# A change to a kernel

A Trainium2 kernel in raw Bass. Each change is traced through the code before it is run; then its result is given, and at the end why.

## The inputs

From the reference program:

~~~python
D_MODEL = 1024
BATCH = 1
SEQ = 512
DEPTH = 1
GRID_W = 64
CTX_LEN = 256
N_HEADS_NA = 8
HEAD_DIM_NA = 64
WIN_H = 8
WIN_W = 16
NA_QCOLS = 16
NA_KCOLS = 32
N_HEADS_MLA = 8
MLA_Q_RANK = 768
MLA_KV_RANK = 256
MLA_NOPE_DIM = 64
MLA_ROPE_DIM = 32
MLA_V_DIM = 64
D_FF = 2816
ROPE_BASE = 10000.0
RMS_EPS = 1e-6
ATTN_QBLOCK = 128
N_MOD = 9
HALF_STEP = 0.5
NA_WIDTH = N_HEADS_NA * HEAD_DIM_NA
MLA_QK_DIM = MLA_NOPE_DIM + MLA_ROPE_DIM
IN_SPLITS = (NA_WIDTH, 2 * NA_WIDTH, 3 * NA_WIDTH, 3 * NA_WIDTH + MLA_Q_RANK,
             3 * NA_WIDTH + MLA_Q_RANK + MLA_KV_RANK,
             3 * NA_WIDTH + MLA_Q_RANK + MLA_KV_RANK + MLA_ROPE_DIM)
IN_COLS = IN_SPLITS[-1] + 2 * D_MODEL
PLE_DIM = 256
ML_HEADS = 4
ML_DQK = 128
ML_DV = 256
ML_CONV = 4
ML_CHUNK = 64
SW_Q_HEADS = 16
SW_KV_HEADS = 4
SW_HEAD_DIM = 64
SW_WINDOW = 128
D_FF_2 = 4 * D_MODEL
EPS = 1e-6
ML_QK_W = ML_HEADS * ML_DQK
ML_V_W = ML_HEADS * ML_DV
SW_Q_W = SW_Q_HEADS * SW_HEAD_DIM
def setup_inputs(seed=0):
    out = dict(first_inputs(seed))
    for name, value in second_inputs(seed + 1).items():
        if name != "x":
            out[name + "_2"] = value
    return out
def setup_inputs(seed=0):
    import zlib
    import numpy as np
    out = dict(_drawn_inputs(seed))
    spreads = {}
    factors = {'norm_g': 4.601,
     'b_gate': 3.954,
     'g_q_lora': 8.0,
     'g_kv_lora': 8.0,
     'rpb': 8.0,
     'mlstm_norm_g_2': 4.099,
     'sinks_2': 36.306,
     'norm_ple_g_2': 35.088}
    for name, (base, spread) in spreads.items():
        noise = np.random.default_rng([zlib.crc32(name.encode()), seed]).standard_normal(out[name].shape)
        drawn = base * np.exp(spread * noise) if base else spread * noise
        out[name] = jnp.asarray(drawn.astype(out[name].dtype))
    for name, factor in factors.items():
        out[name] = (out[name] * factor).astype(out[name].dtype)
    return out
~~~

## The kernel

This version passes the check below. Parts that the changes do not touch are left out, as marked.

~~~python
from contextlib import ExitStack
import numpy as np
import concourse.bass as bass
from concourse import mybir
F32 = mybir.dt.float32
ALU = mybir.AluOpType
ACT = mybir.ActivationFunctionType
AX = mybir.AxisListType
P = 128
D = 1024
KC = D // P
S = 512
# ... lines 13 to 21 left out
ML_Q_RANK, ML_KV_RANK, NOPE, ROPE, V_D = 768, 256, 64, 32, 64
# ... lines 23 to 30 left out
RING = 4
UNIT = 16 * P
# ... lines 33 to 70 left out
HALF = S // 2
THIRDS = T // 2
PHASE = 8
# ... lines 74 to 110 left out
V_DOWN2 = [_downs(DOWN2, 0, 4, True)]
V_UP2.update(_ups(UP2, 16, FF))
V_DOWN2 += [_downs(DOWN2, 1, 4, False), _downs(DOWN2, 2, 3, False)]
# ... lines 114 to 118 left out
V_UP3 = _ups(UP3, 1, 8)
V_DOWN3 = [_downs(DOWN3, 0, 4, False)]
V_UP3.update(_ups(UP3, 8, 12))
V_DOWN3.append(_downs(DOWN3, 1, 4, False))
# ... lines 123 to 128 stand in the diff
TOTALS_2 = [TOTALS_1[-1] + 6 + 4 * n for n in (0, 4, 8, 11)]
TOTALS_M = [TOTALS_2[-1] + 4 * n for n in (1, 2, 3)]
# ... lines 131 to 136 stand in the diff
    places, r = {}, 2
    for v in range(V_FFN1):
        n = 2 if v in V_UP1.values() or v in V_DOWN1[0] else 0 if v in V_DOWN1[3] else 1
        places[v] = range(r, r + n)
        r += n
    return places, r
def copied_upto(v):
    return sum(1 for u in range(v + 1) if FAST[u][2])
ROWS_OF, N_ROWS = _row_places()
def _places(columns):
    at, out = 0, {}
# ... lines 148 to 157 left out
BOTH = [(0, S, 0), (S, T, 1)]
CONTEXT = [(S, T, 1)]
HALVES = [(0, S // 2, 0), (S // 2, S, 0)]
# ... lines 161 to 163 left out
SCALE1, SCALE2, SCALE3, GATE1, GATE2, GATE3 = range(6)
# ... lines 165 to 167 left out
def build(nc, xT, cB, w_ada, params, consts, weights, rpb, pT, out):
    with ExitStack() as ctx:
# ... lines 170 to 175 left out
        bank = ctx.enter_context(nc.psum_tensor("banks", [P, 8, 512], F32))
        x_t = sb("residual", KC * T)
        h_t = sb("normed", KC * T)
        big = sb("big", 20736)
        ring = sb("weight_ring", RING * UNIT)
# ... lines 181 to 194 left out
        X = view(x_t, 0, KC, T)
        H = view(h_t, 0, KC, T)
# ... lines 197 to 209 left out
        def con(name, i, n, rows=P):
            return cst[0:rows, CONST[name] + i:CONST[name] + i + n]
        ident, ones = con("ident", 0, P), con("ones", 0, P)
# ... lines 213 to 241 left out
        HR = [view(big, 0, PHASE, S), view(big, 4096, PHASE, S)]
# ... lines 243 to 249 left out
        def row_sum(buffer, rows, i, p, n=1):
# ... lines 251 to 271 left out
            if buffer == 2 and i == 0:
                t, at = (bias_t, 10 * HALF) if p < 2 else (bm_t, 0)
            elif buffer == 1 and i == 3:
# ... lines 275 to 278 left out
                return t[:, at + p % 2 * HALF:at + (p % 2 + n) * HALF].rearrange("p (k t) -> p k t", k=n)
            block = (HT + [TH])[buffer][:, i - 1, :]
            return block[:, p * HALF:(p + n) * HALF].rearrange("p (k t) -> p k t", k=n)
        Y1, Y2 = H[:, :, S:S + HALF], X[:, :, S:S + HALF]
        SQA, SQB = sq_t[:, 0:2 * S], tmp_t[:, 0:2 * S]
# ... lines 284 to 289 stand in the diff
                else:
                    t, at = (big, 19328 + i * kp * P) if i < 2 else (bm_t, 0) if i == 2 else (cst, 2 * P + 4 * THIRDS)
            elif v < V_LATER:
                t, at = big, 15616 + v % 2 * UNIT + i * kp * P
            elif v < V_FFN2 and (v - V_LATER) % 2 == 0:
                t, at = (big, 19712) if i < 2 else (p_sb, 0)
                at += i % 2 * kp * P
            elif v < V_FFN2:
                t, at = big, 13312 + i * kp * P
            elif V_BEFORE2 <= v < V_FFN3:
                t, at = big, 4096 + v % 2 * UNIT + i * kp * P
            else:
                t, at = big, 16384 + v % 2 * UNIT + i * kp * P
            return t[:, at:at + kp * P]
        def tmps(v):
            s = v % 2
            if v < V_FFN1:
                t = (sq_t, tmp_t)[s]
                return [t[:, i * THIRDS:(i + 1) * THIRDS] for i in range(4)] + [rs[:, s * THIRDS:(s + 1) * THIRDS]]
            if v < V_LATER:
                return [sq_t[:, (3 * s + i) * HALF:(3 * s + i + 1) * HALF] for i in range(3)] + [None, None]
            if v < V_FFN2:
                return MERGE1_TMPS[3 * s:3 * s + 3] + [None, None]
            if V_BEFORE2 <= v < V_FFN3:
                return MERGE2_TMPS[3 * s:3 * s + 3] + [None, None]
            return [bias_t[:, (5 * s + i) * HALF:(5 * s + i + 1) * HALF] for i in range(5)]
# ... lines 316 to 328 left out
        unit_begun = sem("unit_begun")
# ... lines 330 to 333 left out
        dve_c, act_c = sem("dve_chain"), sem("act_chain")
        def stages(count, name, *signals):
            shared = {s: sem(f"{name}_{s}") for s in signals}
            return [dict(shared, base=i * KC, turn=i) for i in range(count)]
# ... lines 338 to 350 left out
        late = st("norm_late", "xnew", "sq", "sq_used", "root", "ready", "y_root")
        nmix = [dict(late, base=i * KC, turn=i, scaled_before=i * KC) for i in range(2)]
# ... lines 353 to 357 left out
        ana = st("att_na", "s", "bias", "max", "exp", "inverse", "norm", "t", "tc", "pv", "oc")
        amla = st("att_mla", "s", "max", "exp", "norm", "t", "tc", "pv", "oc")
        asw = st("att_sw", "s", "biased", "max", "norm", "t", "tc", "pv", "oc")
        lora = st("lora", "sq", "sq_used", "root", "normed")
        gen = st("mla_gen", "kr", "kr_roped", "q", "qc", "rot4", "rot", "q_roped", "k", "kc", "v", "vc")
        mrg1, mrg2 = stages(2, "merge", "gate", "free")
        ple = st("ple", "done", "gate", "free")
        conv = st("conv", "raw", "mixed", "ready")
        prj2 = st("proj2", "done", "act", "dve")
        gate = st("gates", "pre", "exp", "lf", "soft", "rows", "cols", "ready")
        ml = st("mlstm", "bcast", "minus_m", "diag", "e", "s", "w", "used", "acc", "num", "sq", "ssq", "total", "root", "head")
        og = st("ogate", "done", "act", "gate", "free")
        sums, sums_c, prod = sem("weight_sums"), sem("weight_sums_chain"), sem("fast_products")
# ... lines 371 to 383 stand in the diff
            at = 5 * FIRST2 * HALF + f * S
            return bias_t[:, at:at + S]
        OUT1_BANK = ((6, 7), (3 * (1 - FIRST2), 3 * (1 - FIRST2) + 1))
        OUT1_SUM, NB_SUM = 3 * FIRST2 + 2, 3 * (1 - FIRST2) + 2
# ... lines 388 to 393 left out
        def grid_cols(rows, first):
            return rows.rearrange("p (r w) -> p r w", w=GRID_W)[:, :, first:first + K_COLS]
# ... lines 396 to 422 left out
        def slot(n, at=0, k=UNIT):
            base = (n % RING) * UNIT + at
            return ring[:, base:base + k]
        def zones(v):
            return [bank[:, 3 * (v % 2) + i, 0:half_of(v)] for i in range(3)]
# ... lines 428 to 431 left out
        def _(sp):
            def claim(n, i=0):
                if n + (0 if isinstance(i, int) else RING) >= RING:
                    sp.wait_ge(unit_begun, i * RING + (n - RING + 2))
            def load(n, unit, i, floats):
# ... lines 437 to 439 left out
                sp.dma_start(slot(n, 0, floats), src[:, 0:floats]).then_inc(landed[n % RING], 16)
# ... lines 441 to 447 left out
            for name, part, first_unit, count, floats in STREAM:
# ... lines 449 to 454 left out
                if count // RING >= 2:
                    whole = count // RING
                    first = 1 if n < RING else 0
# ... lines 458 to 473 left out
        def _(pe):
            def begin(n, i=0):
                pe.wait_ge(landed[n % RING], i * 16 + 16 * (n // RING + 1))
# ... lines 477 to 481 left out
            def sum_squares(g, k, parts, banks, count=KC):
                pe.wait_ge(g["sq"], g["base"] + k + 1)
                for (a, b, _), n in zip(parts, banks):
                    last = nc.tensor.matmul(bank[:, n, 0:b - a], ones, SQ[:, k % 2, a:b],
                                            start=(k == 0), stop=(k == count - 1))
                return last
            def turn_over(count, rows, at=7, width=S):
                for _ in range(count):
                    nc.tensor.matmul(bank[:, at, 0:width], rows[:, 0:P], rows[:, 0:width], start=True, stop=True)
            def norm_sums(g, parts, banks=(6, 5), between=None):
                for k in range(KC):
                    sum_squares(g, k, parts, banks).then_inc(g["sq_used"], 1)
                    if between is not None and k < KC - 1:
                        turn_over(1, between, 7, P)
            def sums_between(g, parts, k):
                for j in SQUARES_AFTER.get(k, ()):
                    sum_squares(g, j, parts, (5,)).then_inc(g["sq_used"], 1)
            def out_halves(name, g, rhs, banks, free, before, merged, between):
                first = SEQ[name]
# ... lines 501 to 518 left out
            def fast(v, rows, buffer, totals=None, freed=None, lead=None, late=None):
                n, kp = unit_of(v)
                za, zb, zc = zones(v)
                w = [weight_sum(v, i, kp) for i in range(4)]
                def raw(m, j):
                    if v in V_VM:
                        return lambda p: slot(n, (2 * p + j) * 256 + m * P, P)
                    return lambda p: slot(n, (m * 2 * kp + 2 * p + j) * P, P)
                def total(i):
                    return lambda p: w[i][:, p * P:(p + 1) * P]
                def rows_raw(j, l):
                    return lambda p: rows[:, 2 * p + j, l * half_of(v):(l + 1) * half_of(v)]
                def rows_total(i):
                    return lambda p: row_sum(buffer, rows, i, p)[:, 0, :]
                def product(z, stationary, moving, opens, begins=False):
                    if v in V_VM:
                        for q in range(2):
                            for p in range(kp):
                                last = nc.tensor.matmul(z[:, q * P:(q + 1) * P], moving(p)[:, q * P:(q + 1) * P],
                                                        stationary(p), start=opens and p == 0 and q == 0,
                                                        stop=p == kp - 1, skip_group_check=True)
                                if begins and p == 0 and q == 0:
                                    last.then_inc(unit_begun, 1)
                        return last.then_inc(prod, 1)
                    for p in range(kp):
                        last = nc.tensor.matmul(z, stationary(p), moving(p),
                                                start=opens and p == 0, stop=p == kp - 1, skip_group_check=True)
                        if begins and p == 0:
                            last.then_inc(unit_begun, 1)
                    return last.then_inc(prod, 1)
                begin(n)
                if v >= 2:
                    pe.wait_ge(c11, copied_upto(v - 2))
                    pe.wait_ge(took, 5 * (v - 1))
                if freed is not None:
                    pe.wait_ge(hid, freed)
# ... lines 555 to 557 left out
                pe.wait_ge(sums, v + 1)
                if totals is not None:
                    pe.wait_ge(hts, totals)
                product(zb, total(1), rows_total(1), True)
                if late is not None:
                    late()
                product(zc, total(0), rows_total(0), True)
                pe.wait_ge(took, 5 * v + 1)
                product(zb, total(2), rows_total(2), False)
                pe.wait_ge(snap, v + 1)
                product(za, raw(0, 1), rows_raw(1, 0), False)
                pe.wait_ge(took, 5 * v + 2)
# ... lines 570 to 575 stand in the diff
                    fast(units["branch", order[0], o], rows_first, buffer, totals[1])
                    fast(units["gate", order[1], o], H, 3)
                    fast(units["branch", order[1], o], rows_second, buffer + 1, totals[2])
            def first_up(n, s, passes):
                begin(n)
                for i, (ready, before, (a, b, _)) in enumerate(passes):
                    for k in range(KC):
                        pe.wait_ge(ready, before + k + 1)
                        for w in range(2):
                            last = mm(bank[:, 3 * s + w, a:b], slot(n, (w * KC + k) * P, P), H[:, k, a:b], k == 0,
# ... lines 586 to 590 left out
            def fast_down(vs, i, hidden, totals):
                pe.wait_ge(hid, hidden)
                for v in vs:
                    fast(v, HR[i % 2], i % 2, totals)
            def squares_total(g):
                pe.wait_ge(g["added"], 2 * g["turn"] + 2)
                nc.tensor.matmul(bank[:, 6, :], ones, SQA[:, 0:S], start=True, stop=False)
                nc.tensor.matmul(bank[:, 6, :], ones, SQA[:, S:2 * S], start=False, stop=False)
                pe.wait_ge(g["done"], 4 * g["turn"] + 4)
                nc.tensor.matmul(bank[:, 6, :], ones, SQB[:, 0:S], start=False, stop=False)
                nc.tensor.matmul(bank[:, 6, :], ones, SQB[:, S:2 * S], start=False, stop=True).then_inc(g["used"], 1)
            def squares_of_both(g):
                def total(rows, part, at, first):
                    a, b, _ = BOTH[part]
                    for k in range(2):
                        last = nc.tensor.matmul(bank[:, at, 0:b - a], ones, rows[:, k * T + a:k * T + b],
                                                start=first and k == 0, stop=not first and k == 1)
                    return last
                pe.wait_ge(g["added"], 2 * g["turn"] + 2)
# ... lines 610 to 612 left out
                pe.wait_ge(g["done"], 4 * g["turn"] + 4)
                total(SQB1, 0, 6, False).then_inc(g["used"], 1)
                total(SQB1, 1, 7, False).then_inc(g["used"], 1)
            def added_sums(g, parts, banks, added):
# ... lines 617 to 619 left out
                pe.wait_ge(g["sq"], g["base"] + KC)
# ... lines 621 to 623 left out
            still = con("cos", 0, S)
            def transposed(at, rows):
                return nc.tensor.transpose(at, rows, ident)
            def attention(g, units, scores, pieces, turn, values, s_freed, t_banks, o_banks, per_out, together,
                          between=None):
# ... lines 629 to 632 left out
                for i in range(units + 3):
# ... lines 634 to 639 left out
                    if 2 <= i < units + 2:
                        u = i - 2
                        pe.wait_ge(g["norm"], u + 1)
# ... lines 643 to 656 left out
            def first_three(g, n, ready):
                def part(units, c, ks):
                    a, b, _ = BOTH[c]
                    for k in ks:
                        if units[0] == 0:
                            pe.wait_ge(ready, c * KC + k + 1)
                        for f in units:
                            for w in range(2):
                                at = first_bank(f, c, w)
                                ins = nc.tensor.matmul(bank[:, at[0], at[1]:at[1] + b - a],
                                                       slot(n + f, (w * KC + k) * P, P), H[:, k, a:b],
                                                       start=k == 0 and (c == 0 or w == 0), stop=k == KC - 1,
                                                       skip_group_check=True)
# ... lines 670 to 774 left out
            nc.tensor.matmul(bank[:, 5, 0:CTX], ones, SQ[:, 0, S:T], start=True, stop=True).then_inc(lora["sq_used"], 1)
# ... lines 776 to 870 left out
            for t in range(NA_HEADS // 2):
                if t >= 2:
                    pe.wait_ge(gen["kc"], t - 1)
                for k in range(KVR):
                    for at, a, b in ((2 * (t % 2), 0, S), (2 * (t % 2) + 1, S, T)):
                        for e in range(2):
                            last = mm(bank[64 * e:64 * e + NOPE, at, 0:b - a],
                                      slot(n, ((2 * t + e) * KVR + k) * NOPE, NOPE), CKV[:, k, a:b], k == 0, k == KVR - 1)
                            if (t, k, a, e) == (0, 0, 0, 0):
                                last.then_inc(unit_begun, 2)
# ... lines 881 to 914 left out
            def beside_out1(o):
                if o == 0:
                    pe.wait_ge(out1["sq_used"], KC - 1)
                    pe.wait_ge(out1["sq"], KC)
# ... lines 919 to 925 left out
            for i, (x, y, _) in enumerate(HALVES):
                for k in range(KC):
# ... lines 928 to 938 left out
                    if i == 0:
                        for j in SQUARES_LATER.get(k, ()):
                            pe.wait_ge(nb["sq"], KC + j + 1)
                            nc.tensor.matmul(bank[:, NB_SUM, 0:HALF], ones, NB_SQ[:, j, :], start=(j == 0),
                                             stop=(j == KC - 1)).then_inc(nb["sq_used"], 1)
            fast_up([V_UP2[f] for f in range(2, 16)], 1, TOTALS_2[0])
# ... lines 945 to 955 stand in the diff
            for i, (x, y, _) in enumerate(HALVES):
                for k in range(KC):
                    pe.wait_ge(nmix[i]["ready"], nmix[i]["scaled_before"] + k + 1)
                    for b in range(4):
                        last = mm(bank[:, b, x:y], slot(n + b // 2, (b % 2 * KC + k) * P, P), H[:, k, x:y], k == 0,
# ... lines 961 to 968 stand in the diff
                    begin(n)
                for k in range(KC):
                    last = mm(bank[:, b, :], slot(n, (b % 2 * KC + k) * P, P), H[:, k, 0:S], k == 0, k == KC - 1,
                              b % 2 == 0 and k == 0)
                last.then_inc(conv["raw"], 1)
            for b in PROJ2:
                n = SEQ["k_sw"] + b // 2
                if b % 2 == 0:
                    begin(n)
# ... lines 978 to 1004 left out
            pe.wait_ge(c11, copied_upto(V_QSW[3]))
            pe.wait_ge(took, 5 * (V_QSW[3] + 1))
# ... lines 1007 to 1175 left out
        def _(act):
# ... lines 1177 to 1183 left out
            def norm_squares(g, parts):
                (a, b, _), = parts
                for k in range(KC):
                    act.wait_ge(g["xnew"], g["base"] + k + 1)
                    if k >= 2:
                        act.wait_ge(g["sq_used"], g["base"] + k - 1)
                    A(SQ[:, k % 2, a:b], X[:, k, a:b], ACT.Square).then_inc(g["sq"], 1)
# ... lines 1191 to 1203 left out
            def halves_root(n, signal):
                inverse_roots(HALVES, [(n, a) for a, _, _ in HALVES], signal, D)
            def norm(g, parts, shift, banks=(6, 5)):
                act.wait_ge(g["sq_used"], g["base"] + KC)
                root(g, parts, banks, g["root"], D)
                if shift is not None:
                    for k in range(KC):
                        for c, (a, b, col) in enumerate(parts):
                            act.wait_ge(g["scaled"], g["base"] + len(parts) * k + c + 1)
                            A(H[:, k, a:b], H[:, k, a:b], ACT.Identity,
                              bias=MODS[:, shift * KC + k, col:col + 1]).then_inc(g["ready"], 1)
            def post_norm(g, prev, parts):
                act.wait_ge(prev["sq_used"], prev["base"] + KC)
                root(g, parts, (4, 5), g["y_root"], D)
                norm_squares(g, parts)
# ... lines 1219 to 1232 left out
            def half_root(n, i, signal):
                inverse_roots(HALVES[i:i + 1], [(n, HALVES[i][0])], signal, D)
            def nb_squares(i, ks):
                x, y, _ = HALVES[i]
# ... lines 1237 to 1245 left out
            def fast_snap(v):
                s1 = tmps(v)[0]
# ... lines 1248 to 1259 left out
            def up2_units(vs):
                for v in vs:
                    u2, g1 = tmps(v)[1], tmps(v)[4]
# ... lines 1263 to 1277 left out
            def last_down(v0, rows, g):
                for m in range(4):
                    fast_snap(v0 + m)
                    if m >= 1:
                        squares(v0, m - 1, rows, g)
                squares(v0, 3, rows, g)
            def squares(v0, m, rows, g):
# ... lines 1285 to 1345 left out
            def ups1(ts):
                for t in ts:
                    v = V_UP1[t]
                    u2, g1 = tmps(v)[1], tmps(v)[4]
# ... lines 1350 to 1424 left out
            for v in range(0, 10, 2):
                act.wait_ge(vt["done"], v + 1)
                A(VN[:, v, :], bank[:, VT_BANK[v % 4], :], ACT.Copy).then_inc(vt["act"], 1)
                if v in (2, 4):
                    A(SQ[:, v // 2 - 1, :], CKV[:, v // 2 - 1, :], ACT.Square).then_inc(lora["sq"], 1)
# ... lines 1430 to 1434 left out
            for i in range(NA_HEADS * N_BLK + 1):
# ... lines 1436 to 1439 left out
                if i >= 1:
                    u = i - 1
                    act.wait_ge(ana["inverse"], u + 1)
                    A(NA_ROWS[:, u % 6, :], NA_ROWS[:, u % 6, :], ACT.Copy,
                      scale=stat_col(u, 3)).then_inc(ana["norm"], 1)
# ... lines 1445 to 1447 left out
            A(KR[NOPE:QK_D, S:T], bank[NOPE:QK_D, 7, 0:CTX], ACT.Copy).then_inc(proj["act"], 1)
            for i in range(6):
                act.wait_ge(gen["q"], i + 1)
                if i % 3 == 2:
                    A(Q_ROPE[:, i // 3, :], bank[:, 6, :], ACT.Copy, scale=QK_D ** -0.5).then_inc(gen["qc"], 1)
# ... lines 1453 to 1501 left out
            root(nbs[1], HALVES[1:2], (NB_SUM,), nb["root"], D)
# ... lines 1503 to 1505 left out
            for m, v in enumerate(V_DOWN2[0]):
                fast_snap(v)
                act.wait_ge(prod, 7 * v + 5)
                A(Y1[:, 2 * m, :], zones(v)[0], ACT.Copy).then_inc(c11, 1)
            up2_units([V_UP2[f] for f in range(16, FF)])
# ... lines 1511 to 1522 stand in the diff
            logs_and_exps()
            act.wait_ge(prj2["done"], 1)
            for q in range(4):
                last = A(KS[64 * (q // 2):64 * (q // 2) + 64, q % 2, :],
                         bank[64 * (q % 2):64 * (q % 2) + 64, PROJ2_BANK[0], :], ACT.Copy, scale=SW_D ** -0.5)
            last.then_inc(prj2["act"], 1)
            act.wait_ge(prj2["done"], 3)
            A(VS[:, 0:2, :], bank[:, PROJ2_BANK[2], :].rearrange("p (t n) -> p t n", t=2),
              ACT.Copy).then_inc(prj2["act"], 1)
            for m, v in enumerate(V_VM):
                fast_snap(v)
                act.wait_ge(prod, 7 * v + 5)
                A(value_rows(m, 0, 0), like(value_rows(m, 0, 0), zones(v)[0]), ACT.Copy).then_inc(c11, 1)
            for m, v in enumerate(V_QSW):
                fast_snap(v)
                act.wait_ge(prod, 7 * v + 5)
                A(QS[:, 2 * m, 0:HALF], zones(v)[0], ACT.Copy).then_inc(c11, 1)
# ... lines 1540 to 1546 left out
            def og_rows(b):
                act.wait_ge(og["done"], b + 1)
                A(OG[b], bank[:, OG_BANK[b], :], ACT.Copy).then_inc(og["act"], 1)
# ... lines 1550 to 1557 left out
            A(ROWS[0:4, 5, :], ROWS[0:4, 5, :], ACT.Ln, bias=con("ones", 0, 1, 4)).then_inc(gate["soft"], 1)
            def minus_maxima(h):
                act.wait_ge(ml["bcast"], 2 * h + 1)
                A(MINUS_M[h % 2], bank[:, 0, :], ACT.Copy, scale=-1.0).then_inc(ml["minus_m"], 1)
# ... lines 1562 to 1574 left out
            for h in range(X_HEADS):
# ... lines 1576 to 1581 left out
                act.wait_ge(ml["used"], 4 * h + 4)
# ... lines 1583 to 1585 left out
                for v in range(2):
                    act.wait_ge(ml["num"], 2 * h + v + 1)
                    A(NUM_SQ[:, v, :], YA[:, 2 * h + v, :], ACT.Square).then_inc(ml["sq"], 1)
# ... lines 1589 to 1592 left out
                act.wait_ge(ml["total"], h + 1)
# ... lines 1594 to 1609 left out
            def nmlp_square(i, o):
# ... lines 1611 to 1614 left out
                A(SQ[:, o % 2, x:y], X[:, o, x:y], ACT.Square).then_inc(g["sq"], 1)
            def nmlp_root(i):
                act.wait_ge(late["sq_used"], nmlp[i]["base"] + KC)
                half_root(6, i, late["root"])
            def embedded(o):
                act.wait_ge(ple["done"], o + 1)
                A(EMB[:, o, :], bank[:, EMB_BANK[o], :], ACT.Copy).then_inc(ple["gate"], 1)
# ... lines 1622 to 1638 left out
            up3_units(range(8, 12), 2)
            for v in V_DOWN3[1]:
                fast_snap(v)
            up3_units(range(12, 16), 3)
            for v in V_DOWN3[2]:
                fast_snap(v)
            last_down(V_DOWN3[3][0], X, sq3)
            act.wait_ge(sq3["used"], 4)
            root(nple, LAT, (6,), nple["root"], D)
            for o in range(KC + 1):
                if o < KC:
                    act.wait_ge(ple["done"], o + 5)
                    if o >= 2:
                        act.wait_ge(nfin["xnew"], nfin["base"] + o - 1)
                    A(TMP5[:, o % 2, :], bank[:, 2 * (o % 2), :], ACT.Sigmoid).then_inc(ple["gate"], 1)
                    if o == KC - 1:
                        logs_and_exps()
                if o >= 1:
# ... lines 1657 to 1660 left out
                    A(SQ[:, k % 2, 0:S], X[:, k, 0:S], ACT.Square).then_inc(nfin["sq"], 1)
            norm(nfin, LAT, None)
        @block.vector
        def _(dve):
            V = nc.vector
            chain = [0]
            def link(ins):
                chain[0] += 1
                ins.then_inc(dve_c, 1)
                dve.wait_ge(dve_c, chain[0])
            def mark(ins):
                chain[0] += 1
                ins.then_inc(dve_c, 1)
                return chain[0]
            def norm(g, parts, scale, shifted):
                dve.wait_ge(g["root"], g["turn"] + len(parts))
                for k in range(KC):
                    for a, b, col in parts:
                        V.scalar_tensor_tensor(H[:, k, a:b], X[:, k, a:b], scale(k, col), rs[:, a:b], ALU.mult,
                                               ALU.mult).then_inc(g["scaled"] if shifted else g["ready"], 1)
            def post_norm(g, parts, gate_row):
                post_root(g, parts)
                post_add(g, parts, gate_row)
            def post_root(g, parts):
                dve.wait_ge(g["y_root"], g["turn"] + len(parts))
            def post_add(g, parts, gate_row):
                marks = {}
                for k in range(KC + 1):
                    if k < KC:
                        if k >= 2:
                            dve.wait_ge(g["xnew"], g["base"] + len(parts) * (k - 1))
                        for a, b, col in parts:
                            marks[k, col] = mark(V.scalar_tensor_tensor(
                                TMP[:, k % 2, a:b], H[:, k, a:b], COEF[:, gate_row, k, col:col + 1], rs[:, a:b],
                                ALU.mult, ALU.mult))
                    if k >= 1:
                        for a, b, col in parts:
                            dve.wait_ge(dve_c, marks[k - 1, col])
                            V.tensor_tensor(X[:, k - 1, a:b], X[:, k - 1, a:b], TMP[:, (k - 1) % 2, a:b],
                                            ALU.add).then_inc(g["xnew"], 1)
# ... lines 1701 to 1712 left out
            def product(g, f, j, parts):
                def hid(a, b):
                    return HID[:, f, a:b] if isinstance(f, int) else \
                        HID[:, bass.ds(f, 1), a:b].rearrange("p o t -> p (o t)")
                n = len(parts)
                dve.wait_ge(g["act"], n * f + 1)
                if n == 2:
                    V.tensor_tensor(hid(0, S), TMP[:, j, 0:S], bank[:, 7 if isinstance(f, int) and f == 2 else 3 * j + 1, :],
                                    ALU.mult)
                    dve.wait_ge(g["act"], n * f + 2)
                    V.tensor_tensor(hid(S, T), TMP[:, j, S:T], bank[:, 3 * j + 2, CTX:2 * CTX],
                                    ALU.mult).then_inc(g["free"], 1)
                else:
                    V.tensor_tensor(hid(0, S), TMP[:, j, 0:S], bank[:, 3 * j + 1, :], ALU.mult).then_inc(g["free"], 1)
            row_sums_done = [0]
            def row_sums_of(buffer, rows, groups, which):
                half = THIRDS if buffer in (9, 10, 11) else HALF
                def raw(j, l, p, n):
                    return rows[:, 2 * p + j:2 * (p + n):2, l * half:(l + 1) * half]
                def each(i, a, b):
                    for p, n in groups(i):
                        V.tensor_tensor(row_sum(buffer, rows, i, p, n), a(p, n), b(p, n),
                                        ALU.subtract).then_inc(hts, 1)
                        row_sums_done[0] += 1
                    return row_sums_done[0]
                def total(i):
                    return lambda p, n: row_sum(buffer, rows, i, p, n)
# ... lines 1740 to 1758 left out
            def fast_heads(v, last22, pair=None, within=None):
                s1, u2, u3, _, _ = tmps(v)
                _, zb, zc = zones(v)
# ... lines 1762 to 1789 left out
            def first_up3(s):
                for w in range(2):
                    dst = HR[0][:, w, :]
                    dve.wait_ge(first_act, 3 + w)
                    ins = V.tensor_tensor(dst, dst, bank[:, 3 * s + w, :], ALU.mult)
# ... lines 1795 to 1797 left out
            def up2_unit(v, f):
                _, u2, u3, x22, g1 = tmps(v)
# ... lines 1800 to 1827 left out
            def down_add(v, o, old1, old2, new1, new2, hidden=None, pair=None, within=None):
                _, u2, u3, x22, _ = tmps(v)
                if hidden is not None:
                    dve.wait_ge(hid, hidden)
                fast_heads(v, x22, pair, within)
                link(V.tensor_tensor(u2, u2, old2[:, o, :], ALU.add))
                mark(V.tensor_tensor(new2[:, o + 1, :], x22, old2[:, o + 1, :], ALU.add))
                dve.wait_ge(prod, 7 * v + 5)
                mark(V.tensor_tensor(new1[:, o, :], zones(v)[0], old1[:, o, :], ALU.add))
                fast_c21(v, u3)
                dve.wait_ge(took, 5 * v + 4)
                mark(V.tensor_tensor(new1[:, o + 1, :], u3, old1[:, o + 1, :], ALU.add))
                fast_c12(v, new2[:, o, :])
            def squares_within(g, m, a, b):
                def add():
                    dve.wait_ge(g["done"], 4 * g["turn"] + m)
                    V.tensor_tensor(a, a, b, ALU.add).then_inc(g["added"], 1)
                return [lambda: None, add] if m >= 2 else None
# ... lines 1846 to 1849 left out
                    V.tensor_copy(added, rows).then_inc(g["sq_used"], 1)
                else:
                    dve.wait_ge(g["sq_used"], g["base"] + o)
                    V.tensor_tensor(added, added, rows, ALU.add).then_inc(g["sq_used"], 1)
# ... lines 1854 to 1856 left out
            def residual_add(i, o):
                x, y, _ = HALVES[i]
# ... lines 1859 to 1863 left out
            def half_square_added(g, i, o):
                x, y, _ = HALVES[i]
# ... lines 1866 to 1868 left out
                    V.tensor_copy(TMP[:, 0, x:y], SQ[:, o % 2, x:y]).then_inc(g["sq_used"], 1)
                else:
                    dve.wait_ge(g["sq_used"], g["base"] + o)
                    V.tensor_tensor(TMP[:, 0, x:y], TMP[:, 0, x:y], SQ[:, o % 2, x:y], ALU.add).then_inc(g["sq_used"], 1)
# ... lines 1873 to 1944 left out
            def shifted_rows(c):
                a, b, _ = BOTH[c]
# ... lines 1947 to 1984 left out
            def up1_units(ts, pairs):
                for t in ts:
                    v = V_UP1[t]
                    _, u2, u3, x22, g1 = tmps(v)
# ... lines 1989 to 2020 left out
            for m, v in enumerate(V_DOWN1[3]):
                down_add(v, 2 * m, Y1F, Y2F, H[:, :, 0:THIRDS], H[:, :, THIRDS:T],
                         within=squares_within(sq1, m, SQA1, SQB1))
# ... lines 2024 to 2058 left out
                            V.tensor_copy(LORA_SUM, LORA_SQ[:, 0, :]).then_inc(lora["sq_used"], 1)
                        else:
                            dve.wait_ge(lora["sq_used"], k)
                            V.tensor_tensor(LORA_SUM, LORA_SUM, LORA_SQ[:, k % 2, :], ALU.add).then_inc(lora["sq_used"], 1)
# ... lines 2063 to 2072 left out
                    V.tensor_tensor(SQ[:, 0, :], SQ[:, 0, :], SQ[:, 1, :], ALU.add).then_inc(lora["sq_used"], 1)
# ... lines 2074 to 2151 left out
            def mla_normalise(u):
                dve.wait_ge(amla["exp"], u + 1)
                link(V.reciprocal(stat_col(u, 3), stat_col(u, 2)))
                V.tensor_scalar(PM[:, u % 3, :], PM[:, u % 3, :], stat_col(u, 3), None, ALU.mult).then_inc(amla["norm"], 1)
# ... lines 2156 to 2170 left out
            post_norm(nbs[1], HALVES[1:2], GATE2)
# ... lines 2172 to 2176 left out
                up2_unit(V_UP2[f], f)
            for m, v in enumerate(V_DOWN2[0]):
                down2_first(v, 2 * m)
            for f in range(16, FF):
# ... lines 2181 to 2192 stand in the diff
                if b >= 2:
                    dve.wait_ge(conv["ready"], b - 1)
                acc = TMP5[:, b % 2, :]
                link(V.tensor_scalar(acc, bank[:, b, :], par("conv", 4 * b + 3), None, ALU.mult))
                for back in range(1, 4):
                    ins = V.scalar_tensor_tensor(acc[:, back:S], bank[:, b, 0:S - back],
# ... lines 2199 to 2202 left out
            dve.wait_ge(late["ready"], 2 * KC)
# ... lines 2204 to 2241 left out
            def gate_sums():
                dve.wait_ge(dve_c, chain[0])
# ... lines 2244 to 2248 left out
            def sw_normalise(u):
# ... lines 2250 to 2258 left out
                ins.then_inc(asw["norm"], 1)
# ... lines 2260 to 2274 left out
            V.tensor_tensor(ROWS[32:36, 4, :], ROWS[0:4, 3, :], ROWS[0:4, 5, :], ALU.add).then_inc(gate["rows"], 1)
# ... lines 2276 to 2302 left out
            for h in range(X_HEADS):
                ml_weights(h, 2)
                ml_weights(h, 3)
                dve.wait_ge(ml["used"], 4 * h + 4)
# ... lines 2307 to 2316 left out
                V.tensor_tensor(SQ5[:, 2, :], bank[:, 1, :], SQ5[:, 2, :], ALU.add).then_inc(ml["total"], 1)
                dve.wait_ge(ml["root"], h + 1)
                dve.wait_ge(ml["num"], 2 * h + 2)
                for v in range(2):
                    ins = V.scalar_tensor_tensor(YA[:, 2 * h + v, :], YA[:, 2 * h + v, :], par("mlstm_g", 2 * h + v),
# ... lines 2322 to 2343 left out
            dve.wait_ge(late["ready"], 4 * KC)
# ... lines 2345 to 2366 left out
        def _(pool):
# ... lines 2368 to 2381 left out
            def weight_sums(v):
                n, kp = unit_of(v)
                if v in V_VM:
                    a11, a12, a21, a22 = (slot(n).rearrange("p (k j m c) -> p k j m c", j=2, m=2, c=P)[:, :, j, m, :]
                                          for m in range(2) for j in range(2))
                else:
                    a11, a12, a21, a22 = (slot(n, m * 2 * kp * P, 2 * kp * P)
                                          .rearrange("p (k j c) -> p k j c", j=2, c=P)[:, :, j, :]
                                          for m in range(2) for j in range(2))
# ... lines 2391 to 2397 stand in the diff
                pool.wait_ge(sums_c, 2 * v + 1)
                T(w[1], a22, w[2], ALU.subtract).then_inc(sums_c, 1)
                pool.wait_ge(sums_c, 2 * v + 2)
                T(w[3], a12, w[1], ALU.subtract).then_inc(sums, 1)
# ... lines 2402 to 2411 left out
            pool.wait_ge(prod, 7 * V_FFN1)
# ... lines 2413 to 2436 left out
            pool.wait_ge(ml["used"], 4 * X_HEADS)
# ... lines 2438 to 2448 left out
def _weights(i):
# ... lines 2450 to 2480 left out
    between = np.zeros((D, 28), np.float32)
# ... lines 2482 to 2511 left out
def _consts():
# ... lines 2513 to 2517 left out
    half = ROPE // 4
# ... lines 2519 to 2523 left out
        at = NOPE + axis * 2 * half
# ... lines 2525 to 2575 left out
~~~

## The check

Each version is built for the chip and then run in the instruction-level simulator with its race detector on. The run must end, and the outputs must be finite and agree with the reference within bounds. A version can fail by a data race, a semaphore race, a deadlock, NaN or inf, wrong values, a read of memory that it has not written, or a refusal by the build. The simulator fills memory that was never written with NaN and refuses most reads of bytes that still belong to an earlier tile.

## Change 1, to the kernel above

~~~diff
--- before.py
+++ after.py
@@ -123,6 +123,11 @@
 V_UP3.update(_ups(UP3, 12, 16))
 V_DOWN3 += [_downs(DOWN3, 2, 4, False), _downs(DOWN3, 3, 4, False)]
 V_END = len(FAST)
+HALVED = V_DOWN2[2]
+HALVED_ORDER = [("first", 0), ("sum1", 0), ("c11", 0), ("sum2", 0), ("first", 1), ("c21", 0), ("sum1", 1), ("c11", 1),
+                ("sum2", 1), ("first", 2), ("c21", 1), ("sum1", 2), ("c11", 2), ("sum2", 2), ("first", 3), ("c21", 2),
+                ("sum1", 3), ("c11", 3), ("sum2", 3), ("c22", 0), ("c21", 3), ("c22", 1), ("c22", 2), ("c22", 3),
+                ("c12", 0), ("c12", 1), ("c12", 2), ("c12", 3)]
 TOTALS_F = [4 + 4 * n for n in (0, 3, 6, 9, 11)]
 TOTALS_P = TOTALS_F[-1] + 6
 TOTALS_1 = [TOTALS_P + 4 * n for n in (1, 2, 3)]
@@ -131,6 +136,12 @@
 TOTALS_3 = [TOTALS_M[-1] + 6 + 4 * n for n in (0, 4, 8, 12, 16)]
 def unit_of(v):
     return FAST[v][0:2]
+def halved_product(name, m):
+    return 7 * HALVED[0] + HALVED_ORDER.index((name, m)) + 1
+def halved_taken(name, m):
+    at = 3 * m + ("sum1", "sum2", "c21").index(name) if name[0] == "s" or name == "c21" else \
+        12 + m + 4 * ("c22", "c12").index(name)
+    return 5 * HALVED[0] + at + 1
 def half_of(v):
     return THIRDS if v < V_FFN1 else HALF
 def _row_places():
@@ -284,6 +295,9 @@
         Y1F, Y2F = X[:, :, 0:THIRDS], X[:, :, THIRDS:T]
         SQA1, SQB1 = big[:, 0:2 * T], big[:, 2 * T:4 * T]
         def weight_sum(v, i, kp):
+            if v in HALVED and i in (0, 3):
+                at = 13312 + (2 * (v - HALVED[0]) + i // 3) * kp * P
+                return big[:, at:at + kp * P]
             if v < V_FFN1:
                 if v % 2 == 0:
                     t, at = big, 17280 + i * kp * P
@@ -371,13 +385,15 @@
         snap, c11, took = sem("first_copied"), sem("c11_taken"), sem("products_taken")
         silued, hid, hts = sem("second_gate"), sem("hidden_done"), sem("row_sums")
         first_done, first_act = sem("first_unit_done"), sem("first_unit_act")
-        sq1, sq2, sq3 = stages(3, "squares", "done", "added", "used")
+        sq1, sq2, sq3 = (dict(sq, turn=turn) for sq, turn in zip(stages(3, "squares", "done", "added", "used"), (0, 1, 3)))
         SQUARES_AFTER = {1: (0,), 2: (1, 2), 3: (3, 4), 4: (5, 6), 5: (7,)}
         SQUARES_LATER = {3: (0, 1), 4: (2, 3, 4), 5: (5, 6, 7)}
         PLE_BANK = (1, 3, 4, 5)
+        MIX_SUM = 7
         EMB = view(cst, 2 * P, 4, S)
         EMB_BANK = (3 * (V_FFN3 % 2) + 1, 3 * (V_FFN3 % 2) + 2, 5 - 3 * (V_FFN3 % 2), 7)
         FIRST2 = (V_UP2[2] + 1) % 2
+        HALVED_BANK = (3 * (HALVED[0] % 2) + 2, 3 * (HALVED[1] % 2) + 2, 3 * (HALVED[0] % 2), 3 * (HALVED[0] % 2) + 1)
         def first2_bank(f, w):
             return 3 * FIRST2 + w if f == 0 else 6 + w
         def first2_rows(f):
@@ -570,6 +586,59 @@
                 product(zb, raw(1, 1), rows_total(3), False)
                 pe.wait_ge(took, 5 * v + 3)
                 product(zc, total(3), rows_raw(1, 1), False)
+            def fast_halved(vs, rows, buffer, totals, between):
+                v0, kp = vs[0], unit_of(vs[0])[1]
+                last_zone = [bank[:, at, 0:HALF] for at in HALVED_BANK]
+                def raw(v, m, j):
+                    n = unit_of(v)[0]
+                    return lambda p: slot(n, (m * 2 * kp + 2 * p + j) * P, P)
+                def total(v, i):
+                    return lambda p: weight_sum(v, i, kp)[:, p * P:(p + 1) * P]
+                def rows_raw(j, l):
+                    return lambda p: rows[:, 2 * p + j, l * HALF:(l + 1) * HALF]
+                def rows_total(i):
+                    return lambda p: row_sum(buffer, rows, i, p)[:, 0, :]
+                def product(z, stationary, moving, opens, begins=False):
+                    for p in range(kp):
+                        last = nc.tensor.matmul(z, stationary(p), moving(p), start=opens and p == 0, stop=p == kp - 1,
+                                                skip_group_check=True)
+                        if begins and p == 0:
+                            last.then_inc(unit_begun, 1)
+                    last.then_inc(prod, 1)
+                def first(m):
+                    v = vs[m]
+                    begin(unit_of(v)[0])
+                    if m < 2:
+                        pe.wait_ge(c11, copied_upto(v - 2))
+                        pe.wait_ge(took, 5 * (v - 1))
+                    product(zones(v)[0], raw(v, 0, 0), rows_raw(0, 0), True, True)
+                def third(m):
+                    pe.wait_ge(took, halved_taken("sum2", m))
+                    product(zones(vs[m])[1], raw(vs[m], 1, 1), rows_total(3), False)
+                def beyond(m):
+                    product(last_zone[m], total(vs[m], 0), rows_total(0), True)
+                first(0)
+                for m, v in enumerate(vs):
+                    za, zb, _ = zones(v)
+                    pe.wait_ge(sums, v + 1)
+                    pe.wait_ge(hts, totals)
+                    product(zb, total(v, 1), rows_total(1), True)
+                    pe.wait_ge(snap, v + 1)
+                    product(za, raw(v, 0, 1), rows_raw(1, 0), False)
+                    pe.wait_ge(took, halved_taken("sum1", m))
+                    product(zb, total(v, 2), rows_total(2), False)
+                    if m < 3:
+                        first(m + 1)
+                    else:
+                        beyond(0)
+                    third(m)
+                beyond(1)
+                beyond(2)
+                between()
+                beyond(3)
+                for m, v in enumerate(vs):
+                    pe.wait_ge(took, halved_taken("c22", m))
+                    product(last_zone[m], total(v, 3), rows_raw(1, 1), False)
             def merge(units, order, totals, rows_first, rows_second, buffer):
                 for o in range(4):
                     fast(units["gate", order[0], o], H, 3, totals[0])
@@ -945,11 +1014,18 @@
             fast_down(V_DOWN2[0], 0, 8, TOTALS_2[1])
             fast_up([V_UP2[f] for f in range(16, FF)])
             fast_down(V_DOWN2[1], 1, 16, TOTALS_2[2])
-            fast_down(V_DOWN2[2], 2, 22, TOTALS_2[3])
-            squares_total(sq2)
-            turn_over(3, still)
-            norm_sums(nmix[0], HALVES[0:1], (5,), still)
-            turn_over(2, still)
+            def half_squares(i):
+                x, y, _ = HALVES[i]
+                pe.wait_ge(sq2["added"], 2 * sq2["turn"] + 2 * (i + 1))
+                pe.wait_ge(sq2["done"], 4 * sq2["turn"] + 4 * (i + 1))
+                for n, rows in enumerate((SQA, SQB)):
+                    for k in range(2):
+                        last = nc.tensor.matmul(bank[:, 6, x:y], ones, rows[:, k * S + x:k * S + y],
+                                                start=(n, k) == (0, 0), stop=(n, k) == (1, 1), skip_group_check=True)
+                last.then_inc(sq2["used"], 1)
+            pe.wait_ge(hid, 22)
+            fast_halved(V_DOWN2[2], HR[0], 0, TOTALS_2[3], lambda: half_squares(0))
+            norm_sums(nmix[0], HALVES[0:1], (MIX_SUM,))
             n = SEQ["qk_m"]
             begin(n)
             begin(n + 1)
@@ -961,8 +1037,11 @@
                                   k == KC - 1, (i, k, b) in ((0, 0, 0), (1, KC - 1, 2)))
                         if i == 1 and k == KC - 1 and b != 2:
                             last.then_inc(conv["raw"], 2 if b == 3 else 1)
+                    if i == 0 and k == 0:
+                        half_squares(1)
                     if i == 0:
-                        sums_between(nmix[1], HALVES[1:2], k)
+                        for j in SQUARES_LATER.get(k, ()):
+                            sum_squares(nmix[1], j, HALVES[1:2], (MIX_SUM,)).then_inc(late["sq_used"], 1)
             for b in range(4, 8):
                 n = SEQ["qk_m"] + b // 2
                 if b % 2 == 0:
@@ -1511,12 +1590,30 @@
             logs_and_exps()
             for v in V_DOWN2[1]:
                 fast_snap(v)
-            last_down(V_DOWN2[2][0], H, sq2)
+            def half_squares(i, m):
+                x, y, _ = HALVES[i]
+                act.wait_ge(took, halved_taken("c12" if i else "c21", m))
+                if m >= 2:
+                    act.wait_ge(sq2["added"], 2 * (sq2["turn"] + i) + m - 1)
+                A((SQA if m == 0 else SQB).rearrange("p (k t) -> p k t", k=2)[:, :, x:y],
+                  H[:, 2 * m:2 * m + 2, x:y], ACT.Square).then_inc(sq2["done"], 1)
+            for m, v in enumerate(HALVED):
+                act.wait_ge(prod, halved_product("first", m))
+                act.wait_ge(took, halved_taken("c21", m - 2) if m >= 2 else 5 * (v - 1))
+                A(tmps(v)[0], zones(v)[0], ACT.Copy).then_inc(snap, 1)
+                if m >= 1:
+                    half_squares(0, m - 1)
+            half_squares(0, 3)
             act.wait_ge(sq2["used"], 3)
-            halves_root(6, late["y_root"])
-            for g, half in zip(nmix, HALVES):
-                norm_squares(g, [half])
-                norm(g, [half], None, (5,))
+            half_root(6, 0, late["y_root"])
+            norm_squares(nmix[0], HALVES[0:1])
+            norm(nmix[0], HALVES[0:1], None, (MIX_SUM,))
+            for m in range(4):
+                half_squares(1, m)
+            act.wait_ge(sq2["used"], 4)
+            half_root(6, 1, late["y_root"])
+            norm_squares(nmix[1], HALVES[1:2])
+            norm(nmix[1], HALVES[1:2], None, (MIX_SUM,))
             for b in range(8):
                 act.wait_ge(conv["mixed"], b + 1)
                 A(QK[:, b, :], TMP5[:, b % 2, :], ACT.Silu).then_inc(conv["ready"], 1)
@@ -2181,12 +2278,53 @@
                 up2_unit(V_UP2[f], f)
             for m, v in enumerate(V_DOWN2[1]):
                 down_add(v, 2 * m, Y1, Y2, Y1, Y2, *((FF, last_pair(FF, 2)) if m == 0 else ()))
-            for m, v in enumerate(V_DOWN2[2]):
-                down_add(v, 2 * m, Y1, Y2, H[:, :, 0:HALF], H[:, :, HALF:S], within=squares_within(sq2, m, SQA, SQB))
+            def half_squares(i, m):
+                x, y, _ = HALVES[i]
+                a, b = (t.rearrange("p (k t) -> p k t", k=2)[:, :, x:y] for t in (SQA, SQB))
+                dve.wait_ge(sq2["done"], 4 * (sq2["turn"] + i) + m + 1)
+                if m >= 2:
+                    dve.wait_ge(sq2["added"], 2 * (sq2["turn"] + i) + m - 1)
+                V.tensor_tensor(a, a, b, ALU.add).then_inc(sq2["added"], 1)
+            def halved_first(m, v):
+                o = 2 * m
+                s1, u2, u3, x22, _ = tmps(v)
+                za, zb, _ = zones(v)
+                dve.wait_ge(dve_c, chain[0])
+                dve.wait_ge(prod, halved_product("sum1", m))
+                dve.wait_ge(snap, v + 1)
+                V.tensor_tensor(u2, zb, s1, ALU.add).then_inc(took, 1)
+                dve.wait_ge(took, halved_taken("sum1", m))
+                mark(V.tensor_tensor(Y2[:, o, :], Y2[:, o, :], u2, ALU.add))
+                dve.wait_ge(prod, halved_product("c11", m))
+                mark(V.tensor_tensor(H[:, o, 0:HALF], za, Y1[:, o, :], ALU.add))
+                dve.wait_ge(prod, halved_product("sum2", m))
+                V.tensor_tensor(u3, zb, s1, ALU.add).then_inc(took, 1)
+                dve.wait_ge(took, halved_taken("sum2", m))
+                mark(V.tensor_tensor(Y2[:, o + 1, :], Y2[:, o + 1, :], u3, ALU.add))
+                mark(V.tensor_tensor(Y1[:, o + 1, :], Y1[:, o + 1, :], s1, ALU.add))
+                dve.wait_ge(dve_c, chain[0])
+                dve.wait_ge(prod, halved_product("c21", m))
+                V.tensor_tensor(H[:, o + 1, 0:HALF], zb, Y1[:, o + 1, :], ALU.add).then_inc(took, 1)
+            def halved_last(name, m):
+                o = 2 * m + (name == "c22")
+                dve.wait_ge(dve_c, chain[0])
+                dve.wait_ge(prod, halved_product(name, m))
+                V.tensor_tensor(H[:, o, HALF:S], bank[:, HALVED_BANK[m], 0:HALF], Y2[:, o, :],
+                                ALU.add).then_inc(took, 1)
+            for m, v in enumerate(HALVED):
+                halved_first(m, v)
+                if m == 2:
+                    half_squares(0, 1)
+            half_squares(0, 2)
+            for m in range(4):
+                halved_last("c22", m)
             post_norm(nmix[0], HALVES[0:1], GATE3)
-            post_root(nmix[1], HALVES[1:2])
+            for m in range(4):
+                halved_last("c12", m)
             norm(nmix[0], HALVES[0:1], plain("mix_g"), False)
-            post_add(nmix[1], HALVES[1:2], GATE3)
+            half_squares(1, 1)
+            half_squares(1, 2)
+            post_norm(nmix[1], HALVES[1:2], GATE3)
             norm(nmix[1], HALVES[1:2], plain("mix_g"), False)
             for b in range(8):
                 dve.wait_ge(conv["raw"], b + 1)
@@ -2391,7 +2529,9 @@
                 w = [weight_sum(v, i, kp).rearrange("p (k c) -> p k c", c=P) for i in range(4)]
                 T = nc.gpsimd.tensor_tensor
                 pool.wait_ge(landed[n % RING], 16 * (n // RING + 1))
-                if v >= 2:
+                if v in HALVED[2:]:
+                    pool.wait_ge(prod, halved_product("sum2", v - HALVED[0] - 2))
+                elif v >= 2:
                     pool.wait_ge(prod, 7 * (v - 1))
                 T(w[2], a11, a21, ALU.subtract).then_inc(sums_c, 1)
                 T(w[0], a21, a22, ALU.add)
~~~

### Trace

1. The diff in order:
 - Tables: `HALVED = V_DOWN2[2]`, a 28-entry `HALVED_ORDER`, and the `halved_product`/`halved_taken` counts.
 - `weight_sum`: sums 0 and 3 of HALVED units move to `big[13312...]`.
 - `sq1, sq2, sq3` turns become 0, 1, 3. `MIX_SUM = 7` and `HALVED_BANK` are new.
 - PE: `fast_halved`, a half-width `half_squares` into bank 6, and mix sums into bank 7.
 - ACT: `last_down` is replaced by snaps, half squares and two half roots.
 - DVE: `down_add` is replaced by `halved_first`/`halved_last`.
 - Pool: an earlier wait for HALVED[2:].

2. Product order. PE issues first 0; then for m=0 sum1, c11, sum2, first 1, c21; m=1 and m=2 are alike. For m=3 it issues sum1, c11, sum2, c22 0, c21, followed by c22 1..3 and c12 0..3. That is `HALVED_ORDER` entry by entry, 28 = 4 x 7 `prod` increments, so later `7 * v` counts stay right.

3. `took` order. DVE runs `halved_first` with sum1, sum2, c21 (12 increments over four units), then four c22 and four c12: 20 = 4 x 5. `halved_taken` gives 3m+0..2, 12+m and 16+m, plus one, which agrees.

4. Arithmetic. Is the regrouping the same product? `Y2[o]` gains zb+s1 after sum1, and `Y2[o+1]` gains zb+s1 after sum2. c22 adds `Y2[o+1]` to the S1 product, and c12 adds `Y2[o]` to that bank after `total(v, 3)` is accumulated. c21 uses zb plus `Y1[o+1]`, which already holds s1. The terms match `down_add`.

5. PSUM banks of the tail. Let the parity of HALVED[0] be q. c22 2 goes to bank 3q and c22 3 to bank 3q+1, both used by unit 2. Before issuing it, PE has passed `took >= halved_taken("sum2", 3)` in third(3). On DVE that increment follows unit 2's c11 and c21 reads, and `dve.wait_ge(dve_c, chain[0])` covers the c11 reader. ACT's snap of unit 2 was awaited by DVE through `snap`. The reuse is ordered.

6. Weight-sum reuse. Pool writes w[1], w[2] of unit m+2 after `halved_product("sum2", m)`, the last reader of unit m's pair in that slot. w[0], w[3] have their own place for each m: kp=3 (from `_downs(DOWN2, 2, 3, False)`) gives 384 floats, so 13312 to 16384 for four units, ending where the others begin. Whether row sums of buffer 1 lie in that span is decided by left-out lines and stays undecided.

7. Weight ring. Who may overwrite the slot of unit n? `claim` on SP waits `unit_begun >= n - RING + 2` with RING = 4. For load n+4 this is `unit_begun >= n+2`, which is met once unit n+1 has begun. The convention is therefore that beginning unit n+1 proves unit n's slot has been read. The two-unit code for `qk_m` respects it: the second increment is held until `(1, KC - 1, 2)`, after the first unit's last reads.

8. Test `fast_halved` against that. With m=0 and n the ring unit of vs[0], PE issues sum2 0, then `first(m + 1)`, which calls `product(zones(v)[0], raw(v, 0, 0), rows_raw(0, 0), True, True)`. With `begins` true, its p=0 matmul does `last.then_inc(unit_begun, 1)`, bringing the count to n+2. Only afterwards comes `third(m)`: `product(zones(vs[m])[1], raw(vs[m], 1, 1), rows_total(3), False)`. Its stationary operand is `slot(n, (6 + 2 * p + 1) * P, P)`, floats 896 to 1536 of slot n%4.

9. Is anything else holding the load of n+4? SP's printed `claim` waits on `unit_begun` alone. At n+2 the DMA into slot n%4 may start while PE still has the p=1, 2 matmuls of first(1), then the wait for `sum2`, then third(0). No increment follows third(0) that SP would wait for. The same holds for m=1 and m=2, and for m=2 the incoming load is a later unit of the stream. For m=3 third(3) precedes any further begin, so that trip is clean. In the passing `fast`, the third products of unit v all precede the begin of the next unit, so the hazard is new. The Trainium skill (DMA page) says DMA engines do not wait on semaphores, only the issuing sequencer does; nothing orders this DMA write after the matmul's read. This is a data race on `weight_ring`.

10. The squares semaphores. `stages` shares one semaphore per signal. sq1's `squares_of_both` increments `used` twice, reaching 2. Previously sq2's total made 3 and sq3's made 4. Now `half_squares(0)` makes 3 and `half_squares(1)` makes 4, so sq3's total makes 5. `done` and `added` counts are repaired by turn 3: sq3 expects `done` 16 and `added` 8, following 4+8=12 and 2+4=6.

11. Does the reader of `used` follow? The ACT line `act.wait_ge(sq3["used"], 4)` is unchanged. It is satisfied already from sq2, so `root(nple, LAT, (6,), nple["root"], D)` may read bank 6 while PE still writes `squares_total(sq3)`. The preceding `last_down` makes ACT itself finish the squares, which says nothing about PE's sums of them. That is a second unordered access: a PE write against an ACT read of the same bank, the collision the PSUM page forbids, with an unfinished sum as its value.

12. Remaining places. Bank 6 between halves: the second half's `start` comes after `norm_sums(nmix[0])`, which needs `xnew`; those need the first y root, so bank 6's first read is over. The new `tensor_tensor` operands use at most one PSUM input each, which is legal.

13. Weighing. Two independent faults are of one kind. The ring overwrite in FFN2's last pass comes first, since SP stands ready at exactly that count. The stale `used` threshold near the end follows, if the run gets there. Deadlock is not indicated, as the waits are met early rather than never. The forecast is a data race reported on the weight ring.

Verdict before the run: it fails with a data race (chance of passing: 4 in 100).

### Result

The version failed with a data race.

~~~text
RaceCondition: Single-core race (core 0)
READ(weight_ring) without proper synchronization with prior op WRITE(weight_ring) that updates weights_landed_1 to 448, but this READ only waited on weights_landed_1 >= 432. The prior op is SDMA packets on HWDGE queue of SP (qSPDynamicHW) engines 0,1,2,3,4,5,6,7,8,9,10,11,12,13,14,15 (#109 on engine 0).
Prior Instruction I-331 :  SP DMACopy wait:S[unit_begun]>=107 out=[dt.float32@weight_ring_set+2048:[[8192, 128], [1, 2048]]] in=[dt.float32@weights_set+29622272:[[2048, 128], [1, 2048]]] queue=qSPDynamicHW mode=Copy oob_is_err=True cce_op=AluOpType.bypass single_packet=False ant_dge_precooked=True  update:S[weights_landed_1]+=16
Current Instruction I-5439 :  PE Matmult wait:S[products_taken]>=437 out=[dt.float32@banks_set+2048:[[4096, 128], [1, 256]]] in=[dt.float32@big_set+10240:[[20736, 128], [1, 256]], dt.float32@weight_ring_set+2944:[[8192, 128], [1, 128]]] start_tensor_calc=False stop_tensor_calc=False tile_size=(128, 128) tile_position=(0, 0) 
~~~

## Trying a fix

Steps 7 to 9 found it. I-5439 reads slot 1 at 2944 - 2048 = 896, which is third(0) of unit 105 (landed 432). I-331 loads unit 109 (landed 448) at unit_begun 107, supplied by first(1). Step 11's stale sq3 threshold is mended too.

~~~diff
--- before.py
+++ after.py
@@ -612,5 +612,5 @@
                         pe.wait_ge(c11, copied_upto(v - 2))
                         pe.wait_ge(took, 5 * (v - 1))
-                    product(zones(v)[0], raw(v, 0, 0), rows_raw(0, 0), True, True)
+                    product(zones(v)[0], raw(v, 0, 0), rows_raw(0, 0), True, m == 0)
                 def third(m):
                     pe.wait_ge(took, halved_taken("sum2", m))
@@ -623,5 +623,5 @@
                     pe.wait_ge(sums, v + 1)
                     pe.wait_ge(hts, totals)
-                    product(zb, total(v, 1), rows_total(1), True)
+                    product(zb, total(v, 1), rows_total(1), True, m > 0)
                     pe.wait_ge(snap, v + 1)
                     product(za, raw(v, 0, 1), rows_raw(1, 0), False)
@@ -1741,5 +1741,5 @@
                 fast_snap(v)
             last_down(V_DOWN3[3][0], X, sq3)
-            act.wait_ge(sq3["used"], 4)
+            act.wait_ge(sq3["used"], 5)
             root(nple, LAT, (6,), nple["root"], D)
             for o in range(KC + 1):
~~~

For units 1 to 3 the begun increment moves to the first sum1 matmul, after third of the unit before, so every raw read precedes the count that frees its slot. Each unit still adds one, and its own load never needs that increment. The used signals total 2 + 2 + 1 = 5. The remaining risk is the left-out layout of big and the left-out counts of the squares helper. Chance of passing: 84 in 100.

The patched version passed the check.

The run confirms that moving the begun increment behind `third` cures the ring race and that the counts still balance; the patched version was not run on a chip. Only the instant at which a slot is released moves, so a load may start later; the interleaved products stay. The change of `sq3["used"]` to 5 mends the other printed place. No run tested it alone, so it rests on the recount.

## Why change 1 failed

The deciding rule is the code's: beginning unit n+1 releases unit n's slot. Before the change it held because `fast` issued all the products of one unit before the next unit began. The Trainium skill (TensorE page) says matmuls complete in program order, so an increment on the later sum1 matmul also covers the reads of the previous `third`.

For `used` the rule is that a threshold on a shared count must include all earlier increments; the extra half sum raised sq3's total by one.

A chip could be harmed too: the skill's DMA page says DMA engines do not wait on semaphores, only the issuing sequencer does, so new weights could reach the product (not run).

The trace in hindsight. The trace's forecast of a failure by data race on the weight ring was right. Steps 7, 8 and 9 decided it, and they hold: the increment in `first(m + 1)` meets the claim before `third(m)` has read.

Step 11's second fault was real by the code. The patched version does not have it. No run shows it failing, since the ring race came first.

Step 6 left open, on unprinted lines, whether the row sums of buffer 1 overlap the moved weight sums. The first message does not settle that; the patched version kept the placement and passed the check.

To carry over. When products of successive units are interleaved, check that the increment which releases a ring slot still follows the last read of that slot in the new issue order. When a shared counting semaphore gains increments, recount every later threshold on it.
